# Handshake of the granules that skip the high/low split: how the Scalar and Vector engines pass them on through `hi_ready` and `lo_ready`

A Trainium2 kernel in raw Bass, reviewed for correctness before it was run.

## The reference

~~~python
import jax, jax.numpy as jnp
from jax import lax
import numpy as np
D_MODEL = 2048
BATCH = 1
SEQ = 256
DEPTH = 2
N_MIXERS = 2
NORM_EPS = 1e-6
ATT_HEADS = 16
ATT_HEAD_DIM = D_MODEL // ATT_HEADS
ATT_WIDTH = ATT_HEADS * ATT_HEAD_DIM
MOBA_BLOCK = 256
MOBA_TOPK = 3
MOBA_QCHUNK = 16
ROPE_THETA = 10000.0
MLSTM_HEADS = 8
MLSTM_V_WIDTH = 2 * D_MODEL
MLSTM_V_DIM = MLSTM_V_WIDTH // MLSTM_HEADS
MLSTM_QK_DIM = MLSTM_V_DIM // 2
MLSTM_QK_WIDTH = MLSTM_HEADS * MLSTM_QK_DIM
MLSTM_CONV = 4
MLSTM_CHUNK = 64
MLSTM_IN_WIDTH = 2 * MLSTM_QK_WIDTH + 3 * MLSTM_V_WIDTH + 2 * MLSTM_HEADS
kernel_name = "hybrid_moba_mlstm_adaln"
def rms_norm(x, w):
    xf = x.astype(jnp.float32)
    y = xf * lax.rsqrt(jnp.mean(xf * xf, axis=-1, keepdims=True) + NORM_EPS)
    return (y * w.astype(jnp.float32)).astype(x.dtype)
def rope(x):
    S, D = x.shape[1], x.shape[-1]
    half = D // 2
    inv = ROPE_THETA ** (-jnp.arange(half, dtype=jnp.float32) / half)
    ang = jnp.arange(S, dtype=jnp.float32)[:, None] * inv[None, :]
    cos = jnp.cos(ang)[None, :, None, :]
    sin = jnp.sin(ang)[None, :, None, :]
    xf = x.astype(jnp.float32)
    x1, x2 = xf[..., :half], xf[..., half:]
    return jnp.concatenate([x1 * cos - x2 * sin, x2 * cos + x1 * sin], axis=-1).astype(x.dtype)
def moba_attention(q, k, v):
    B, H, S, D = q.shape
    BS, QC = MOBA_BLOCK, MOBA_QCHUNK
    nb = -(-S // BS)
    pad = nb * BS - S
    kb = jnp.pad(k, ((0, 0), (0, 0), (0, pad), (0, 0))).reshape(B, H, nb, BS, D)
    vb = jnp.pad(v, ((0, 0), (0, 0), (0, pad), (0, 0))).reshape(B, H, nb, BS, D)
    k_mean = jnp.mean(kb.astype(jnp.float32), axis=3)
    q_blk = jnp.arange(S) // BS
    gate = jnp.einsum('bhsd,bhnd->bhsn', q.astype(jnp.float32), k_mean)
    past = jnp.arange(nb)[None, :] < q_blk[:, None]
    gate = jnp.where(past, gate, -jnp.inf)
    topk = min(MOBA_TOPK, nb)
    _, sel = lax.top_k(gate, topk)
    sel_ok = sel < q_blk[:, None]
    nq = S // QC
    scale = D ** -0.5
    def to_chunks(a):
        a = a.reshape(B, H, nq, QC, *a.shape[3:])
        return jnp.moveaxis(a, 2, 0)
    def chunk_fn(args):
        q_c, sel_c, ok_c, c_idx = args
        t0 = c_idx * QC
        blk = t0 // BS
        k_own = lax.dynamic_index_in_dim(kb, blk, axis=2, keepdims=False)
        v_own = lax.dynamic_index_in_dim(vb, blk, axis=2, keepdims=False)
        s_own = jnp.einsum('bhqd,bhkd->bhqk', q_c, k_own).astype(jnp.float32) * scale
        q_pos = t0 + jnp.arange(QC)
        k_pos = blk * BS + jnp.arange(BS)
        s_own = jnp.where(k_pos[None, :] <= q_pos[:, None], s_own, -jnp.inf)
        flat = sel_c.reshape(B, H, QC * topk)[:, :, :, None, None]
        k_sel = jnp.take_along_axis(kb, flat, axis=2).reshape(B, H, QC, topk, BS, D)
        v_sel = jnp.take_along_axis(vb, flat, axis=2).reshape(B, H, QC, topk, BS, D)
        s_sel = jnp.einsum('bhqd,bhqrkd->bhqrk', q_c, k_sel).astype(jnp.float32) * scale
        s_sel = jnp.where(ok_c[..., None], s_sel, -jnp.inf).reshape(B, H, QC, topk * BS)
        p = jax.nn.softmax(jnp.concatenate([s_own, s_sel], axis=-1), axis=-1)
        p_own = p[..., :BS].astype(v.dtype)
        p_sel = p[..., BS:].reshape(B, H, QC, topk, BS).astype(v.dtype)
        return (jnp.einsum('bhqk,bhkd->bhqd', p_own, v_own)
                + jnp.einsum('bhqrk,bhqrkd->bhqd', p_sel, v_sel))
    out = lax.map(chunk_fn, (to_chunks(q), to_chunks(sel), to_chunks(sel_ok), jnp.arange(nq)))
    return jnp.moveaxis(out, 0, 2).reshape(B, H, S, D)
def moba_branch(h, w_in, q_norm_w, k_norm_w, w_out):
    B, S, _ = h.shape
    proj = h @ w_in
    q, k, v, z = jnp.split(proj, 4, axis=-1)
    shp = (B, S, ATT_HEADS, ATT_HEAD_DIM)
    q = rope(rms_norm(q.reshape(shp), q_norm_w))
    k = rope(rms_norm(k.reshape(shp), k_norm_w))
    v = v.reshape(shp)
    o = moba_attention(q.transpose(0, 2, 1, 3), k.transpose(0, 2, 1, 3), v.transpose(0, 2, 1, 3))
    o = o.transpose(0, 2, 1, 3).reshape(B, S, ATT_WIDTH)
    return (o * jax.nn.silu(z)) @ w_out
def causal_depthwise_conv(x, w):
    K, C = w.shape
    return lax.conv_general_dilated(
        x, w[:, None, :].astype(x.dtype), window_strides=(1,), padding=[(K - 1, 0)],
        dimension_numbers=('NWC', 'WIO', 'NWC'), feature_group_count=C)
def mlstm_chunkwise(q, k, v, i_pre, f_pre):
    B, H, S, dk = q.shape
    dv = v.shape[-1]
    L = MLSTM_CHUNK
    nc = S // L
    q = q.astype(jnp.float32)
    k = k.astype(jnp.float32) * (dk ** -0.5)
    v = v.astype(jnp.float32)
    log_f = jax.nn.log_sigmoid(f_pre.astype(jnp.float32))
    i_pre = i_pre.astype(jnp.float32)
    def chunks(a):
        return jnp.moveaxis(a.reshape(B, H, nc, L, *a.shape[3:]), 2, 0)
    causal = jnp.tril(jnp.ones((L, L), dtype=bool))
    def step(carry, xs):
        C, n, m = carry
        qc, kc, vc, ic, lfc = xs
        b = jnp.cumsum(lfc, axis=-1)
        log_inter = b + m[..., None]
        log_D = b[..., :, None] - b[..., None, :] + ic[..., None, :]
        log_D = jnp.where(causal, log_D, -jnp.inf)
        m_t = jnp.maximum(log_inter, jnp.max(log_D, axis=-1))
        w_inter = jnp.exp(log_inter - m_t)
        s_qk = jnp.einsum('bhtd,bhsd->bhts', qc, kc) * jnp.exp(log_D - m_t[..., None])
        num = (w_inter[..., None] * jnp.einsum('bhtd,bhde->bhte', qc, C)
               + jnp.einsum('bhts,bhse->bhte', s_qk, vc))
        den = w_inter * jnp.einsum('bhtd,bhd->bht', qc, n) + jnp.sum(s_qk, axis=-1)
        h = num / jnp.maximum(jnp.abs(den), jnp.exp(-m_t))[..., None]
        b_L = b[..., -1]
        log_s = b_L[..., None] - b + ic
        m_new = jnp.maximum(b_L + m, jnp.max(log_s, axis=-1))
        decay = jnp.exp(b_L + m - m_new)
        ws = jnp.exp(log_s - m_new[..., None])
        C_new = decay[..., None, None] * C + jnp.einsum('bhs,bhsd,bhse->bhde', ws, kc, vc)
        n_new = decay[..., None] * n + jnp.einsum('bhs,bhsd->bhd', ws, kc)
        return (C_new, n_new, m_new), h
    init = (jnp.zeros((B, H, dk, dv), jnp.float32), jnp.zeros((B, H, dk), jnp.float32),
            jnp.zeros((B, H), jnp.float32))
    _, hs = lax.scan(step, init, (chunks(q), chunks(k), chunks(v), chunks(i_pre), chunks(log_f)))
    return jnp.moveaxis(hs, 0, 2).reshape(B, H, S, dv)
def mlstm_branch(h, w_in, gate_b, conv_w, norm_w, w_out):
    B, S, _ = h.shape
    H, dk, dv = MLSTM_HEADS, MLSTM_QK_DIM, MLSTM_V_DIM
    proj = h @ w_in
    o1 = 2 * MLSTM_QK_WIDTH
    o2 = o1 + MLSTM_V_WIDTH
    o3 = o2 + MLSTM_V_WIDTH
    o4 = o3 + MLSTM_V_WIDTH
    qk = jax.nn.silu(causal_depthwise_conv(proj[..., :o1], conv_w))
    q = qk[..., :MLSTM_QK_WIDTH].reshape(B, S, H, dk).transpose(0, 2, 1, 3)
    k = qk[..., MLSTM_QK_WIDTH:].reshape(B, S, H, dk).transpose(0, 2, 1, 3)
    v = proj[..., o1:o2].reshape(B, S, H, dv).transpose(0, 2, 1, 3)
    o_gate = jax.nn.sigmoid(proj[..., o2:o3])
    z = proj[..., o3:o4]
    gates = proj[..., o4:].astype(jnp.float32) + gate_b.astype(jnp.float32)
    i_pre = gates[..., :H].transpose(0, 2, 1)
    f_pre = gates[..., H:].transpose(0, 2, 1)
    hc = mlstm_chunkwise(q, k, v, i_pre, f_pre)
    hc = hc.transpose(0, 2, 1, 3).astype(h.dtype)
    hn = rms_norm(hc, norm_w.reshape(H, dv)).reshape(B, S, MLSTM_V_WIDTH)
    return (hn * o_gate * jax.nn.silu(z)) @ w_out
def setup_inputs(seed: int = 0) -> dict:
    key = jax.random.key(seed)
    ks = jax.random.split(key, 16)
    d = D_MODEL
    n_att = (DEPTH + 1) // 2
    n_ml = DEPTH // 2
    nrm = jax.random.normal
    x = nrm(ks[0], (BATCH, SEQ, d), jnp.float32)
    c = nrm(ks[1], (BATCH, d), jnp.float32)
    norm_w = 1.0 + 0.02 * nrm(ks[2], (DEPTH, d), jnp.float32)
    ada_w = nrm(ks[3], (DEPTH, d, 3 * d), jnp.float32) * d ** -0.5
    ada_b = 0.02 * nrm(ks[4], (DEPTH, 3 * d), jnp.float32)
    att_w_in = nrm(ks[5], (n_att, d, 4 * ATT_WIDTH), jnp.float32) * d ** -0.5
    att_q_norm = 1.0 + 0.02 * nrm(ks[6], (n_att, ATT_HEAD_DIM), jnp.float32)
    att_k_norm = 1.0 + 0.02 * nrm(ks[7], (n_att, ATT_HEAD_DIM), jnp.float32)
    att_w_out = nrm(ks[8], (n_att, ATT_WIDTH, d), jnp.float32) * ATT_WIDTH ** -0.5
    mlstm_w_in = nrm(ks[9], (n_ml, d, MLSTM_IN_WIDTH), jnp.float32) * d ** -0.5
    i_bias = 0.1 * nrm(ks[10], (n_ml, MLSTM_HEADS), jnp.float32)
    f_bias = 3.0 + 3.0 * jax.random.uniform(ks[11], (n_ml, MLSTM_HEADS), jnp.float32)
    mlstm_gate_b = jnp.concatenate([i_bias, f_bias], axis=-1)
    mlstm_conv_w = nrm(ks[12], (n_ml, MLSTM_CONV, 2 * MLSTM_QK_WIDTH), jnp.float32) * MLSTM_CONV ** -0.5
    mlstm_norm_w = 1.0 + 0.02 * nrm(ks[13], (n_ml, MLSTM_V_WIDTH), jnp.float32)
    mlstm_w_out = nrm(ks[14], (n_ml, MLSTM_V_WIDTH, d), jnp.float32) * MLSTM_V_WIDTH ** -0.5
    return {"x": x, "c": c, "norm_w": norm_w, "ada_w": ada_w, "ada_b": ada_b,
            "att_w_in": att_w_in, "att_q_norm": att_q_norm, "att_k_norm": att_k_norm,
            "att_w_out": att_w_out, "mlstm_w_in": mlstm_w_in, "mlstm_gate_b": mlstm_gate_b,
            "mlstm_conv_w": mlstm_conv_w, "mlstm_norm_w": mlstm_norm_w, "mlstm_w_out": mlstm_w_out}
def reference(x, c, norm_w, ada_w, ada_b, att_w_in, att_q_norm, att_k_norm, att_w_out,
              mlstm_w_in, mlstm_gate_b, mlstm_conv_w, mlstm_norm_w, mlstm_w_out):
    cond = jax.nn.silu(c)
    for layer in range(DEPTH):
        mod = cond @ ada_w[layer] + ada_b[layer]
        shift, scale, gate = jnp.split(mod, 3, axis=-1)
        h = rms_norm(x, norm_w[layer]) * (1.0 + scale[:, None, :]) + shift[:, None, :]
        j = layer // N_MIXERS
        if layer % N_MIXERS == 0:
            y = moba_branch(h, att_w_in[j], att_q_norm[j], att_k_norm[j], att_w_out[j])
        else:
            y = mlstm_branch(h, mlstm_w_in[j], mlstm_gate_b[j], mlstm_conv_w[j],
                             mlstm_norm_w[j], mlstm_w_out[j])
        x = x + gate[:, None, :] * y
    return x
_drawn_inputs = setup_inputs
def setup_inputs(seed=0):
    import zlib
    import numpy as np
    out = dict(_drawn_inputs(seed))
    spreads = {}
    factors = {'norm_w': 6.063, 'att_q_norm': 8.0, 'att_k_norm': 8.0, 'mlstm_norm_w': 8.0}
    for name, (base, spread) in spreads.items():
        noise = np.random.default_rng([zlib.crc32(name.encode()), seed]).standard_normal(out[name].shape)
        drawn = base * np.exp(spread * noise) if base else spread * noise
        out[name] = __import__('jax').numpy.asarray(drawn.astype(out[name].dtype))
    for name, factor in factors.items():
        out[name] = (out[name] * factor).astype(out[name].dtype)
    return out
~~~

## The kernel before

This version failed with a semaphore race:

~~~text
SemaphoreRace: Activation (I-1524) increments semaphore 114:hi_ready from 10 to 11 and is not ordered after DVE (I-3212)'s wait for it >= 9, which can be met by Activation (I-1518) (incremented it to 9) and also by this update: on hardware the wait may pass after either.
~~~

Parts that the change does not touch are left out, as marked.

~~~python
from contextlib import ExitStack
import concourse.bass as bass
from concourse import mybir
ALU = mybir.AluOpType
ACT = mybir.ActivationFunctionType
AX = mybir.AxisListType
F32 = mybir.dt.float32
F32R = mybir.dt.float32r
BF16 = mybir.dt.bfloat16
P = 128
D = 2048
SEQ = 256
NT = SEQ // P
KT = D // P
EPS = 1e-6
H0, HD = 16, 128
G0 = 4
HG = H0 // G0
H1, DK, DV = 8, 256, 512
QK1 = H1 * DK
VW1 = H1 * DV
TAPS = 4
SCALE0 = float(HD) ** -0.5
SCALE1 = float(DK) ** -0.5
MASKED = -1e36
NC = 512
KG = 2
UNIT = KT // KG
BODY = 5 * UNIT
HEAD = 4 * UNIT
LEAD = 5
ADA_SLOTS = 4
ADA_START = 8
CHUNKS = D // NC
Q_, K_, V_, Z_, O_ = range(5)
def unit0(u, g, places):
    return [(u, g, r) for r in places]
BLOCKS0 = [
    [(Q_, 0, 0), (K_, 0, 0)] + unit0(Z_, 0, (0, 1)) + [(Q_, 0, 1)] + unit0(Z_, 1, (0, 1)) + [(K_, 0, 1)]
    + unit0(Z_, 2, (0, 1)) + [(V_, 0, 0), (V_, 0, 1)] + unit0(V_, 1, (0, 1)),
    [(Q_, 0, 2), (K_, 0, 2)] + unit0(Z_, 0, (2, 3)) + [(V_, 0, 2)] + unit0(Z_, 1, (2, 3))
    + [(Q_, 0, 3), (K_, 0, 3), (V_, 0, 3)],
    unit0(Z_, 2, range(2, 6)) + [(Q_, 0, 4)] + unit0(V_, 1, range(2, 6)) + [(K_, 0, 4)] + unit0(Z_, 0, (4, 5))
    + [(Q_, 0, 5), (K_, 0, 5), (V_, 0, 4), (V_, 0, 5)],
    unit0(Q_, 0, (6, 7)) + unit0(K_, 0, (6, 7)) + unit0(V_, 0, (6, 7)) + unit0(Z_, 0, (6, 7))
    + unit0(Z_, 1, range(4, 8)) + unit0(Z_, 2, (6, 7)) + unit0(V_, 1, (6, 7)),
]
START = sum(len(b) for b in BLOCKS0)
GROUP0 = [0, START, START + 3 * UNIT, START + 7 * UNIT]
LAST0 = GROUP0[G0 - 1] + BODY
def order0():
    out = [g for b in BLOCKS0 for g in b]
    for g in range(1, G0):
        out += [(u, g, r) for u in ((Q_, K_), (Q_, K_, V_), (Q_, K_, V_, Z_))[g - 1] for r in range(UNIT)]
        out += [(O_, g - 1, r) for r in range(UNIT)]
    return out + [(O_, G0 - 1, r) for r in range(UNIT)]
ORDER0 = order0()
NG0 = len(ORDER0)
PLAIN = [c for c in range(START) if ORDER0[c][:2] == (V_, 0) and ORDER0[c][2] < 6]
IN0 = 12
def in_parts(u, g):
    return (u == Z_ and g < G0 - 1) or (u == V_ and g == 1)
GATE_STEP, F_ROW = 24, 64
GATE_M = F_ROW + H1
GATE_W = GATE_STEP * (KT - 1) + GATE_M
C_ID, C_TRI, C_MASK, C_COS, C_SIN = 0, P, 3 * P, 4 * P, 4 * P + NT * HD
C_ALL = 4 * P + 2 * NT * HD
def build(nc, x, c, norm_w, ada_w, ada_b, att_w_in, att_q_norm, att_k_norm, att_w_out,
          mlstm_w_in, mlstm_gate_b, mlstm_conv_w, mlstm_norm_w, mlstm_w_out, consts, out):
    w_in0 = att_w_in[0].rearrange("(t p) n -> p t n", p=P)
    w_out0 = att_w_out[0].rearrange("(t p) n -> p t n", p=P)
    w_in1 = mlstm_w_in[0].rearrange("(t p) n -> p t n", p=P)
    w_out1 = mlstm_w_out[0].rearrange("(t p) n -> p t n", p=P)
    ada = [ada_w[l].rearrange("(t p) (s n) -> p t s n", p=P, n=D) for l in range(2)]
    ada_rows = ada_b.rearrange("l (s n) -> l s n", n=D)
    x_v = x[0].rearrange("(t p) n -> p t n", p=P)
    out_v = out[0].rearrange("(t p) n -> p t n", p=P)
    ctx = ExitStack()
    with ctx:
        def sb(name, shape, dt=F32):
            return ctx.enter_context(nc.sbuf_tensor(name, shape, dt))
        raw = sb("raw", [P, LEAD, KG * NC])
        w_hi = sb("w_hi", [P, LEAD, KG * NC], F32R)
        w_lo = sb("w_lo", [P, LEAD, KG * NC], F32R)
        h_hi = sb("h_hi", [P, KT, SEQ], F32R)
        h_lo = sb("h_lo", [P, KT, SEQ], F32R)
        with ExitStack() as opening_only:
            ada_more = opening_only.enter_context(nc.sbuf_tensor("ada_more", [P, 2, 2, NC], F32))
        y_hi = sb("y_hi", [P, 4, SEQ], F32R)
        y_lo = sb("y_lo", [P, 4, SEQ], F32R)
        stream = sb("stream", [P, NT, D])
        ada_raw = sb("ada_raw", [P, ADA_SLOTS, 2, NC])
        ada_acc = sb("ada_acc", [P, 2, 2, NC])
        ada_bias = sb("ada_bias", [P, 2, NC])
        gate = sb("gate", [P, D])
        scale_c = sb("scale_c", [P, 2, KT])
        shift_c = sb("shift_c", [P, 2, KT])
        cond = sb("cond", [P, KT])
        const = sb("const", [P, C_COS])
        mask_b = sb("mask_b", [P, P], BF16)
        ident_b = sb("ident_b", [P, P], BF16)
        ones = sb("ones", [P, P])
        neg_half = sb("neg_half", [P, 16])
        eps_c = sb("eps_c", [P, 16])
        per_hd = sb("per_hd", [P, 16])
        per_dv = sb("per_dv", [P, NT])
        norm_c = sb("norm_c", [P, 2 * KT])
        vnorm_c = sb("vnorm_c", [P, VW1 // P])
        conv_c = sb("conv_c", [P, 2 * QK1 // P, TAPS])
        with ExitStack() as layer0_only:
            rope_a, rope_b = (layer0_only.enter_context(nc.sbuf_tensor(n, [P, 2, NT, HD], F32))
                              for n in ("rope_a", "rope_b"))
        v1_lo = sb("v1_lo", [P, NT, NC], F32R)
        gate_w = sb("gate_w", [P, KT, 2 * H1])
        gate_hi = sb("gate_hi", [P, GATE_W], F32R)
        gate_lo = sb("gate_lo", [P, GATE_W], F32R)
        gate_b = sb("gate_b", [P, 1])
        a_dram = nc.dram_tensor("a_scratch", (H1, SEQ), F32, kind="Internal").ap()
        stat = sb("stat", [P, 112])
        with ExitStack() as shared_space:
            work = shared_space.enter_context(nc.sbuf_tensor("work", [P, 9728 + 4 * (SEQ + 3)], F32))
        sb("work_cv", [P, 1024])
        v1_hi = sb("v1_hi", [P, NT, NC], F32R)
        sb("work_gates", [P, 5888 - 2048])
        pT1_hi = sb("pT1_hi", [P, 3 * P], F32R)
        sb("work_decays", [P, 9344 - 6272])
        pT1_lo = sb("pT1_lo", [P, 3 * P], F32R)
        sb("work_rest", [P, 4 * (SEQ + 3)])
        def part(a, n, pat=None, **kw):
            v = work[:, a:a + n]
            return v.rearrange(pat, **kw) if pat else v
        xn = part(0, 4096, "p (t n) -> p t n", t=NT)
        conv_rows = raw[:].rearrange("p l n -> p (l n)")[0:TAPS, 0:2 * QK1]
        qk_norm = part(8192, 256, "p (s d) -> p s d", s=2)
        trig = part(8448, 512, "p (s t d) -> p s t d", s=2, t=NT)
        rows_c = work[0:KT, 8960:9088]
        rows_n = work[0:2 * KT, 9088:9216]
        rows_v = work[0:VW1 // P, 9216:9344]
        h_full = part(4096, 1024, "p (b n) -> p b n", b=2)
        h_whole = part(0, 4096, "p (q n) -> p q n", q=UNIT)
        def h_of(layer, q):
            return h_full[:, q % 2] if layer else h_whole[:, q]
        qk_in = part(0, 2048, "p (s t h d) -> p s t h d", s=2, t=NT, h=HG)
        qkT = part(0, 2048, "p (h s t) -> p h s t", h=HG, s=2)
        rot = part(2048, 2048, "p (s t h d) -> p s t h d", s=2, t=NT, h=HG)
        pT0 = part(2048, 1536, "p (h n) -> p h n", h=HG)
        swapped = part(4096, 1024, "p (t h d) -> p t h d", t=NT, h=HG)
        v0 = part(5120, 1024, "p (t n) -> p t n", t=NT)
        p0 = part(7168, 1536, "p (h n) -> p h n", h=HG)
        dump0 = part(7168, 1024, "p (t h d) -> p t h d", t=NT, h=HG)
        y0 = part(8704, 1024, "p (t n) -> p t n", t=NT)
        z_work = part(6144, 1024, "p (t n) -> p t n", t=NT)
        z0 = [z_work, gate[:, 0:NT * NC].rearrange("p (t n) -> p t n", t=NT),
              gate[:, NT * NC:2 * NT * NC].rearrange("p (t n) -> p t n", t=NT), z_work]
        v_pad = part(9728, 1024, "p (t n) -> p t n", t=NT)
        v_of = [v0, v_pad, v0, v0]
        parts = [z0[0], z0[1], z0[2], v_pad]
        xnT = stream[:].rearrange("p t n -> p (t n)").rearrange("p (k s) -> p k s", s=SEQ)
        cv = part(0, 1024, "p (j t) -> p j t", j=4)
        o1 = part(2048, 1024, "p (t n) -> p t n", t=NT)
        z1 = part(3072, 1024, "p (t n) -> p t n", t=NT)
        y1 = part(4096, 1024, "p (t n) -> p t n", t=NT)
        decay = part(5120, 384)
        p1 = part(5504, 384)
        a_bc = part(6272, H1 * 384, "p (h n) -> p h n", h=H1)
        qk_tok = y1
        qk_pad = part(9728, 4 * (SEQ + 3), "p (j t) -> p j t", j=4)
        i_row = work[0:H1, 2048:2304]
        f_row = work[0:H1, 2304:2560]
# ... lines 170 to 204 left out
        both = [ctx.enter_context(nc.psum_tensor(f"proj{a}", [P, NT, NC], F32)) for a in range(2)]
        mixes = [ctx.enter_context(nc.psum_tensor(f"mix{a}", [P, 2, NC], F32)) for a in range(2)]
        proj = [[both[a][:, t, :] for t in range(NT)] for a in range(2)]
        mix = [mixes[i // 2][:, i % 2, :] for i in range(4)]
        def sem(name):
            return ctx.enter_context(nc.semaphore(name))
# ... lines 211 to 214 left out
        cond_ready, rows_out, masks_ready, rope_table = (sem(n) for n in (
            "cond_ready", "rows_out", "masks_ready", "rope_table"))
        pad_zeroed, half_set, hi_ready, lo_ready = (sem(n) for n in (
            "pad_zeroed", "half_set", "hi_ready", "lo_ready"))
        granule_used, ada_tile, ada_bias_in, ada_summed = (sem(n) for n in (
            "granule_used", "ada_tile", "ada_bias_in", "ada_summed"))
# ... lines 221 to 256 left out
        raw_in = [ctx.enter_context(nc.semaphore(f"raw_in{i}")) for i in range(LEAD)]
        ada_in = [ctx.enter_context(nc.semaphore(f"ada_in{i}")) for i in range(ADA_START)]
# ... lines 259 to 272 left out
        MOD, GATE = 0, 1
        ADA_LATE = 4 * KT
        ADA_GATE0 = ADA_LATE + 4 * KT
        ADA_GATE1 = ADA_GATE0 + 2 * KT
        SUM_AFTER = {10: 1, 21: 2, 36: 3}
        SUM_MOD1 = {70: 4, 87: 5, 95: 6, 110: 7}
        Z_COPIES = ((0, 3), (1, 6), (2, 9), (3, 13))
        Z_ADDS = ((0, 17, z_copied, 1), (1, 20, z_copied, 2), (2, 27, z_copied, 3), (3, 32, z_copied, 4),
                  (0, 35, z_added, 1), (0, 47, z_added, 5), (1, 51, z_added, 2), (2, 53, z_added, 3),
                  (3, 55, z_added, 4))
        X_AFTER = {3: [0, 1], 4: [2, 3]}
        X_AGAIN = 147
# ... lines 285 to 320 left out
        def load_raw(sp, it, c, src):
            wait(sp, lo_ready, number(it, c) - LEAD + 1)
            sp.dma_start(raw[:, c % LEAD, :].rearrange("p (t n) -> p t n", t=KG), src
                         ).then_inc(raw_in[c % LEAD], 16)
# ... lines 325 to 332 left out
        def load_in1(sp, h, it, c, i):
            u, t0 = i // UNIT, KG * (i % UNIT)
            if u == 0:
                wait(sp, lo_ready, number(it, c) - LEAD + 1)
                dst = raw[:, c % LEAD, :].rearrange("p (t j n) -> p t j n", t=KG, j=2)
                for j in range(2):
# ... lines 339 to 361 left out
                sp.dma_start(bias, ada_rows[layer:layer + 1, cols[0], cols[1]]).then_inc(ada_bias_in, 16)
            wait(sp, ada_tile, n + 1 - (ADA_START if n < ADA_LATE + ADA_SLOTS else ADA_SLOTS))
            dst = ada_slot[slot_of(n)]
            if kind == GATE:
                dst = dst.rearrange("p s n -> p (s n)")
            sp.dma_start(dst, ada[layer][:, n % KT, cols[0], cols[1]]).then_inc(ada_in[slot_of(n)], 16)
        def sp_group1(sp, it, at={}):
            for i in range(BODY):
                if i < HEAD:
                    load_in1(sp, it + 1, it, NG0 + HEAD + i, i)
                else:
                    load_out(sp, w_out1, it, it, NG0 + HEAD + i, i - HEAD)
                for a in at.get(i - LEAD, []):
                    load_ada(sp, ADA_GATE1 + KT + a)
        def sp_program(sp):
            sp.dma_start(rows_c, c[0].rearrange("(t p) -> t p", p=P)).then_inc(c_in, 16)
            sp.dma_start(const[:], consts[:, 0:C_COS]).then_inc(consts_in, 16)
            sp.dma_start(rows_n, norm_w.rearrange("l (t p) -> (l t) p", p=P)).then_inc(c_in, 16)
            sp.wait_ge(bias_zeroed, 1)
            for n in range(KT):
                load_ada(sp, n)
                if n == 3:
                    sp.dma_start(rows_v, mlstm_norm_w[0].rearrange("(t p) -> t p", p=P)).then_inc(rows_in, 16)
                    sp.dma_start(conv_rows, mlstm_conv_w[0]).then_inc(rows_in, 16)
                for q in X_AFTER.get(n, []):
                    sp.dma_start(stream[:, :, q * NC:(q + 1) * NC], x_v[:, :, q * NC:(q + 1) * NC]).then_inc(x_in, 16)
            sp.wait_ge(conv_turned, 1)
            for i in range(-LEAD, NG0 - LEAD):
                load0(sp, i + LEAD)
                for n in TAKES0.get(i, []):
                    load_ada(sp, n)
                if i == 20:
                    sp.dma_start(trig, consts[:, C_COS:C_ALL].rearrange("p (s t d) -> p s t d", s=2, t=NT)
                                 ).then_inc(norms_in, 16)
                    for j, w in enumerate((att_q_norm, att_k_norm)):
                        sp.dma_start(qk_norm[:, j, :], w[0:1, :].to_broadcast([P, HD])).then_inc(norms_in, 16)
                if i == START:
                    for j, row in enumerate((0, F_ROW)):
                        sp.dma_start(gate_b[row:row + H1, :],
                                     mlstm_gate_b[0, j * H1:(j + 1) * H1].rearrange("(h o) -> h o", o=1)
                                     ).then_inc(gates_in, 16)
                    sp.dma_start(gate_w[:], w_in1[:, :, 2 * QK1 + 3 * VW1:]).then_inc(gates_in, 16)
                if i == X_AGAIN:
                    sp.wait_ge(ada_tile, ADA_GATE1)
                    for q in range(CHUNKS):
                        sp.dma_start(ada_raw[:, q], x_v[:, :, q * NC:(q + 1) * NC]).then_inc(x_again, 16)
            for i in range(HEAD):
                load_in1(sp, 0, 0, NG0 + i, i)
                for a in AT_GATE1[0].get(i - LEAD, []):
                    if a == 0:
                        sp.wait_ge(x1_chunk, CHUNKS)
                    load_ada(sp, ADA_GATE1 + a)
            sp_group1(sp, 0, AT_GATE1[1])
            with sp.Fori(1, H1 - 2) as it:
                sp_group1(sp, it)
            sp_group1(sp, H1 - 2)
            base = NG0 + HEAD + (H1 - 1) * BODY
            for q in range(UNIT):
                load_out(sp, w_out1, H1 - 1, 0, base + q, q)
            for q in range(CHUNKS):
                sp.wait_ge(out_evac, 2 + CHUNKS * (G0 + H1 - 1) + q + 1)
                sp.dma_start(out_v[:, :, q * NC:(q + 1) * NC], stream[:, :, q * NC:(q + 1) * NC]
                             ).then_inc(stored, 16)
            sp.wait_ge(stored, 16 * CHUNKS)
        def plain(it, c):
            return isinstance(it, int) and it == 0 and c in PLAIN
        def hi(act, it, c):
            if plain(it, c):
                act.wait_ge(raw_in[c % LEAD], fills(it, c) * 16)
                wait(act, granule_used, number(it, c) - LEAD + 1)
                act.sem_inc(hi_ready, 1)
                return
            act.wait_ge(raw_in[c % LEAD], fills(it, c) * 16)
            wait(act, granule_used, number(it, c) - LEAD + 1)
            act.activation(w_hi[:, c % LEAD, :], raw[:, c % LEAD, :], ACT.Copy).then_inc(hi_ready, 1)
        def squares(act, layer, q):
            if layer == 0:
                act.wait_ge(x_in, 16 * CHUNKS)
            else:
                act.wait_ge(x1_chunk, q + 1)
            for t in range(1 if layer and q == CHUNKS - 1 else NT):
                act.activation(xn[:, t, q * NC:(q + 1) * NC], stream[:, t, q * NC:(q + 1) * NC],
                               ACT.Square, scale=float(D) ** -0.5, accum_out=xsq[:, t, q:q + 1]
                               ).then_inc(xsq_ready, 1)
        def norm_act(act, layer):
            act.wait_ge(xrs_step, layer + 1)
            for q in range(CHUNKS):
                if layer == 1 and q > 1:
                    h_make(act, 1, 2 * (q - 2))
                    h_make(act, 1, 2 * (q - 2) + 1)
                act.activation(xn[:, 0, q * NC:(q + 1) * NC], stream[:, 0, q * NC:(q + 1) * NC],
                               ACT.Copy, scale=xrs[:, 0:1]).then_inc(xn_act, 1)
        def turn_bank(layer, q):
            return mix[q % 4] if layer or q < 4 else proj[q // 2 % 2][q % 2]
        def xnT_evac(act, q):
            act.wait_ge(ht_done, q + 1)
            act.activation(xnT[:, 2 * q:2 * q + 2, :].rearrange("p k s -> p (k s)"), turn_bank(0, q)[:], ACT.Copy
                           ).then_inc(xnT_act, 1)
        def by_both(layer, q):
            return q % 2 == 1 if layer else q == 0
        def h_make(act, layer, q):
            act.wait_ge(mod_out, q // 2 + 1 if layer == 0 else 2 * CHUNKS)
            if layer:
                act.wait_ge(ht_done, UNIT + q + 1)
            else:
                act.wait_ge(xnT_act, q + 1)
            wait(act, h_ready, UNIT * layer + q - 1)
            for k in range(2):
                kt = 2 * q + k
                src = turn_bank(layer, q)[:, k * SEQ:(k + 1) * SEQ] if layer else xnT[:, kt, :]
                op = act.activation(h_hi[:, kt, :], src, ACT.Identity, scale=scale_c[:, layer, kt:kt + 1],
                                    bias=shift_c[:, layer, kt:kt + 1])
                if by_both(layer, q):
                    op.then_inc(h_act, 1)
                    continue
                act.activation(h_of(layer, q)[:, k * SEQ:(k + 1) * SEQ], src, ACT.Identity,
                               scale=scale_c[:, layer, kt:kt + 1],
                               bias=shift_c[:, layer, kt:kt + 1]).then_inc(h_act, 1)
        def z_copy(act, j, c):
            act.wait_ge(granule_used, c + 1)
            act.activation(parts[j], mixes[1][:], ACT.Copy).then_inc(z_copied, 1)
        def z_silu(act):
            for g in range(G0 - 1):
                act.wait_ge(z_added, 6 + g)
                act.activation(z0[g], z0[g], ACT.Silu).then_inc(z_ready, 1)
        def q_evac(act, g, c):
            wait(act, s0_done, g)
            qk_evac(act, g, 0, c)
        def qk_evac(act, g, u, c):
            act.wait_ge(granule_used, c + 1)
            ps = pair0(u, g, UNIT - 1)
            act.activation(qk_in[:, u].rearrange("p t h d -> p t (h d)"), ps[:], ACT.Copy)
            wait(act, in_evac, in0(g, u) - 1)
            for t in range(NT):
                for h in range(HG):
                    i = (u * NT + t) * HG + h
                    op = act.activation(dump0[:, t, h], ps[:, t, h * HD:(h + 1) * HD],
                                        ACT.Square, accum_out=qk_ss[:, i:i + 1])
            op.then_inc(in_evac, 1)
        def vz_evac(act, g, u, c, dst, func=ACT.Copy):
            act.wait_ge(granule_used, c + 1)
            act.activation(dst, pair0(u, g, UNIT - 1)[:], func).then_inc(in_evac, 1)
        def copy_evac(act, u, end, dst, func=ACT.Copy):
            act.wait_ge(granule_used, end)
            act.activation(dst, both[u % 2][:], func).then_inc(in_evac, 1)
        def qkT_evac(act, g):
            act.wait_ge(qkt_done, g + 1)
            for i in range(2):
                op = act.activation(qkT[:, 2 * i:2 * i + 2].rearrange("p h s t -> p h (s t)"), mixes[i][:], ACT.Copy)
            op.then_inc(qkT_ready, 1)
        def exp0(act, g):
# ... lines 513 to 520 left out
        def pT0_evac(act, g):
            act.wait_ge(pt0_done, g + 1)
            for i in range(2):
                op = act.activation(pT0[:, 2 * i:2 * i + 2, :], mixes[i][:, :, 0:3 * P], ACT.Copy)
            op.then_inc(pT0_ready, 1)
        def y_hi_act(act, n, scales=None, y_hi=y_hi[:]):
            act.wait_ge(yt_done, n + 1)
            if scales is None:
                op = act.activation(y_hi.rearrange("p (a f) s -> p a (f s)", a=2), mixes[1][:], ACT.Copy)
            else:
                for f in range(4):
                    op = act.activation(y_hi[:, f, :], mix[2 + f // 2][:, (f % 2) * SEQ:(f % 2 + 1) * SEQ], ACT.Copy,
                                        scale=vnorm_c[:, bass.ds(scales * 4 + f, 1)])
            op.then_inc(y_hi_ready, 1)
        def gate_evac(act, bank, b):
            act.wait_ge(gate_summed, b + 1)
            act.activation(gate[:, (b % CHUNKS) * NC:(b % CHUNKS + 1) * NC], mix[bank][:], ACT.Copy
                           ).then_inc(gate_out, 1)
        def qk_copy(act, h, end):
            act.wait_ge(granule_used, end)
            act.activation(qk_tok, both[0][:], ACT.Copy).then_inc(in_evac, 1)
        def conv_in(act, h):
            act.wait_ge(qk_turned, h + 1)
            act.activation(qk_pad[:, :, TAPS - 1:], mixes[1][:].rearrange("p b (j t) -> p (b j) t", j=2), ACT.Copy
                           ).then_inc(qk_padded, 1)
        def silu_qk(act, h):
# ... lines 547 to 558 left out
        def pT1_evac(act, h):
            act.wait_ge(pt1_done, h + 1)
            act.activation(pT1_hi[:], mix[1][:, 0:3 * P], ACT.Copy).then_inc(pT1_hi_ready, 1)
        def v1_evac(act, h, end):
            act.wait_ge(granule_used, end)
            act.activation(v1_hi[:], both[1][:], ACT.Copy).then_inc(v1_hi_ready, 1)
        def squares1(act, h):
            act.wait_ge(pv1_done, h + 1)
# ... lines 567 to 580 left out
                    31: [lambda: copy_evac(act, 3, end(3), z1, ACT.Silu)]}
        def run(eng, prepare, it, base, n, tasks, start=0, first={}):
            for i in range(start, n):
                for task in first.get(i, []):
                    task()
                prepare(eng, it, base + i + LEAD)
                for task in tasks.get(i, []):
                    task()
        def merged(*tables):
            out = {}
            for t in tables:
                for i, tasks in t.items():
                    out.setdefault(i, []).extend(tasks)
            return out
        def gate_tasks(fn, places, b0):
            return {p: [lambda j=j, bank=bank: fn(bank, b0 + j)] for j, (p, bank) in enumerate(places)}
        def act_program(act):
            act.wait_ge(consts_in, 16)
            act.activation(mask_b[:], const[:, C_MASK:C_MASK + P], ACT.Copy)
            act.activation(ident_b[:], ident, ACT.Copy).then_inc(masks_ready, 1)
            act.wait_ge(rows_turned, 1)
            act.activation(cond[:], proj[1][0][:, 0:KT], ACT.Silu).then_inc(cond_ready, 1)
            for q in range(CHUNKS):
                squares(act, 0, q)
            norm_act(act, 0)
            for q in range(UNIT):
                xnT_evac(act, q)
            layer0 = merged(
                {-5: [lambda: h_make(act, 0, 0)], -4: [lambda: h_make(act, 0, 1)]},
                {i: [lambda b=b: h_make(act, 0, 2 * b), lambda b=b: h_make(act, 0, 2 * b + 1)]
                 for i, b in SUM_AFTER.items()},
                {41: [lambda: q_evac(act, 0, 41)], 43: [lambda: qk_evac(act, 0, 1, 43)],
                 45: [lambda: vz_evac(act, 0, V_, 45, v0)], 51: [lambda: qkT_evac(act, 0)],
                 54: [lambda: exp0(act, 0)], 58: [lambda: pT0_evac(act, 0)], 60: [lambda: z_silu(act)],
                 65: [lambda: y_hi_act(act, 0)], 68: [lambda: gates_hi(act)]},
                *[{GROUP0[g] + 7: [lambda g=g: q_evac(act, g, GROUP0[g] + 7)],
                   GROUP0[g] + 15: [lambda g=g: qk_evac(act, g, 1, GROUP0[g] + 15)],
                   GROUP0[g] + late0(g) + 20: [lambda g=g: qkT_evac(act, g)],
                   GROUP0[g] + late0(g) + 23: ([] if g == 1 else [lambda g=g: vz_evac(act, g, V_, GROUP0[g] + 23, v0)])
                   + [lambda g=g: exp0(act, g)],
                   GROUP0[g] + late0(g) + 27: [lambda g=g: pT0_evac(act, g)]} for g in range(1, G0)],
                {GROUP0[1] + 35: [lambda: y_hi_act(act, 1)], GROUP0[2] + 34: [lambda: y_hi_act(act, 2)],
                 GROUP0[3] + 31: [lambda: vz_evac(act, 3, Z_, GROUP0[3] + 31, z0[3], ACT.Silu)],
                 GROUP0[3] + 34: [lambda: y_hi_act(act, 3, None, y_hi_last)]},
                {LAST0 + 2 * q + 3: [lambda q=q: squares(act, 1, q)] for q in range(CHUNKS - 1)},
                gate_tasks(lambda bank, b: gate_evac(act, bank, b), SUM_GATE0, 0))
            run(act, hi, 0, 0, NG0, layer0, -LEAD, {i: [lambda j=j, i=i: z_copy(act, j, i)] for j, i in Z_COPIES})
            squares(act, 1, CHUNKS - 1)
            norm_act(act, 1)
            for q in range(4, UNIT):
                h_make(act, 1, q)
            run(act, hi, 0, NG0, HEAD, merged(
                {8: [lambda: gates_evac(act), lambda: gates_log(act)], 12: [lambda: floor_exp(act)]},
                act_group1(act, 0, 0, NG0),
                gate_tasks(lambda bank, b: gate_evac(act, bank, b), SUM_GATE1, CHUNKS)))
            run(act, hi, 0, NG0 + HEAD, BODY, merged(
                {1: [lambda: y_hi_act(act, G0, 0)]}, act_group1(act, 1, 0, NG0 + HEAD),
                gate_tasks(lambda bank, b: gate_evac(act, bank, b), SUM_GATE1, CHUNKS + 2)))
            with act.Fori(1, H1 - 2) as it:
                run(act, hi, it, NG0 + HEAD, BODY, merged(
                    {1: [lambda: y_hi_act(act, it + G0, it)]}, act_group1(act, it + 1, it, NG0 + HEAD)))
            it = H1 - 2
            run(act, hi, it, NG0 + HEAD, BODY, merged(
                {1: [lambda: y_hi_act(act, it + G0, it)],
                 34: [lambda: y_hi_act(act, G0 + H1 - 1, H1 - 1, y_hi_last)]},
                act_group1(act, H1 - 1, it, NG0 + HEAD)))
            run(act, hi, 0, NG0 + HEAD + (H1 - 1) * BODY, UNIT - LEAD, {})
        def lo(dve, it, c):
            dve.wait_ge(hi_ready, number(it, c) + 1)
            if plain(it, c):
                dve.sem_inc(lo_ready, 1)
                return
            dve.tensor_tensor(w_lo[:, c % LEAD, :], raw[:, c % LEAD, :], w_hi[:, c % LEAD, :].bitcast(F32),
                              ALU.subtract).then_inc(lo_ready, 1)
        def take_ada(dve, n):
            dve.wait_ge(ada_in[slot_of(n)], slot_fills(n) * 16)
            t, flat = n % KT, "p s n -> p (s n)"
            w, sum_ = ada_slot[slot_of(n)].rearrange(flat), ada_acc[:, n // KT % 2].rearrange(flat)
            if t:
                dve.wait_ge(ada_tile, n)
                other = sum_
            else:
                if n >= ADA_GATE1:
                    dve.wait_ge(gate_summed, 2 * ((n - ADA_GATE1) // KT + 1))
                else:
                    wait(dve, ada_summed, n // KT - 1)
                dve.wait_ge(ada_bias_in, (n // KT + 1) * 16)
                other = ada_bias[:].rearrange(flat)
            dve.scalar_tensor_tensor(out=sum_, in0=w, scalar=cond[:, t:t + 1], in1=other,
                                     op0=ALU.mult, op1=ALU.add).then_inc(ada_tile, 1)
        def mod_evac(dve, bank, k, layer, b):
            dve.wait_ge(ada_summed, k + 1)
            at = slice(b * 4 + layer * KT, b * 4 + layer * KT + 4)
            dve.tensor_copy(shift_flat[:, at], mix[bank][:, 0:4])
            dve.scalar_tensor_tensor(out=scale_flat[:, at], in0=mix[bank][:, 4:8], scalar=1.0, in1=norm_c[:, at],
                                     op0=ALU.add, op1=ALU.mult).then_inc(mod_out, 1)
        def z_add(dve, j, c, sem_, value):
            dve.wait_ge(granule_used, c + 1)
            dve.wait_ge(sem_, value)
            dve.tensor_tensor(parts[j], pair0(*ORDER0[c])[:], parts[j], ALU.add).then_inc(z_added, 1)
        def norm_sum(dve, layer):
            dve.wait_ge(xsq_ready, NT * CHUNKS * (layer + 1) - layer)
            if layer:
                dve.wait_ge(xsq_dve, 1)
            dve.wait_ge(half_set, 1)
            dve.tensor_reduce(xss, xsq, AX.X, ALU.add).then_inc(xss_ready, 1)
        def norm_scale(dve, layer):
            dve.wait_ge(xrs_step, layer + 1)
            for q in range(CHUNKS):
                if layer == 1 and q > 1:
                    h_rest(dve, 1, 2 * (q - 2))
                    h_rest(dve, 1, 2 * (q - 2) + 1)
                dve.tensor_scalar(xn[:, 1, q * NC:(q + 1) * NC], stream[:, 1, q * NC:(q + 1) * NC],
                                  xrs[:, 1:2], None, ALU.mult).then_inc(xn_dve, 1)
        def h_rest(dve, layer, q):
            if by_both(layer, q):
                if layer:
                    dve.wait_ge(ht_done, UNIT + q + 1)
                else:
                    dve.wait_ge(mod_out, 1)
                    dve.wait_ge(xnT_act, q + 1)
                for k in range(2):
                    kt = 2 * q + k
                    src = turn_bank(1, q)[:, k * SEQ:(k + 1) * SEQ] if layer else xnT[:, kt, :]
                    if layer:
                        dve.wait_ge(h_act, KT + 2 * (q + 1))
                    op = dve.tensor_scalar(h_of(layer, q)[:, k * SEQ:(k + 1) * SEQ], src,
                                           scale_c[:, layer, kt:kt + 1], shift_c[:, layer, kt:kt + 1], ALU.mult, ALU.add)
                op.then_inc(h_full_ready, 1)
                dve.wait_ge(h_full_ready, layer + layer * (q // 2) + 1)
            dve.wait_ge(h_act, KT * layer + 2 * (q + 1))
            dve.tensor_tensor(h_lo[:, 2 * q:2 * q + 2, :].rearrange("p k t -> p (k t)"), h_of(layer, q),
                              h_hi[:, 2 * q:2 * q + 2, :].rearrange("p k t -> p (k t)").bitcast(F32),
                              ALU.subtract).then_inc(h_ready, 1)
        def rope_tables(dve):
            dve.wait_ge(norms_in, 48)
            half = HD // 2
            for i in range(2):
                for t in range(NT):
                    dve.tensor_tensor(rope_a[:, i, t, :], trig[:, 0, t, :], qk_norm[:, i, :], ALU.mult)
                    dve.tensor_tensor(rope_b[:, i, t, 0:half], trig[:, 1, t, 0:half], qk_norm[:, i, half:HD], ALU.mult)
# ... lines 722 to 883 left out
        def gates_hi(act):
            act.wait_ge(gates_in, 48)
            act.wait_ge(gate_zeroed, 2)
            for i in range(2):
                for hi_part, w in zip(gate_part(gate_hi, i), gate_raw(i)):
                    op = act.activation(hi_part, w, ACT.Copy)
            op.then_inc(gate_hi_ready, 1)
        def gates_lo(dve):
# ... lines 892 to 905 left out
        def floor_exp(act):
            act.wait_ge(m_done, 1)
            act.activation(neg_m_flat, mix[2][:, 0:16], ACT.Copy, scale=-1.0).then_inc(neg_m_ready, 1)
            act.activation(floor_m[:].rearrange("p t h -> p (t h)"), mix[2][:, 16:32], ACT.Exp, scale=-1.0
                           ).then_inc(floor_ready, 1)
# ... lines 911 to 1013 left out
        def gpsimd_program(pool):
# ... lines 1015 to 1017 left out
            pool.memset(gate_lo[:].bitcast(F32), 0.0).then_inc(gate_zeroed, 1)
            pool.memset(eps_c[:], EPS)
            pool.memset(per_hd[:], 1.0 / HD)
            pool.memset(per_dv[:], 1.0 / DV)
# ... lines 1022 to 1031 left out
            pool.wait_ge(out_evac, 2)
            pool.sem_inc(stream_zeroed, 1)
            for g in range(G0):
                pool.wait_ge(in_evac, in0(g, 1))
                pool.tensor_tensor(qk_rs, qk_ss, per_hd[:], ALU.mult).then_inc(qk_rs_step, 1)
                pool.wait_ge(qk_rs_step, 3 * g + 1)
                pool.tensor_tensor(qk_rs, qk_rs, eps_c[:], ALU.add).then_inc(qk_rs_step, 1)
                pool.wait_ge(qk_rs_step, 3 * g + 2)
                pool.tensor_tensor(qk_rs, qk_rs, neg_half[:, 0:16], ALU.pow).then_inc(qk_rs_step, 1)
# ... lines 1041 to 1048 left out
            with pool.Fori(0, H1) as h:
# ... lines 1050 to 1052 left out
                for n, (operand, op) in enumerate(((ss1, ALU.mult), (per_dv[:], ALU.mult),
                                                   (eps_c[:, 0:NT], ALU.add), (neg_half[:, 0:NT], ALU.pow))):
                    pool.wait_ge(coef_step, 6 * h + (n + 1))
                    pool.tensor_tensor(t1, t1, operand, op).then_inc(coef_step, 1)
# ... lines 1057 to 1068 left out
        def granule0(pe, c):
            u, g, r = ORDER0[c]
            pe.wait_ge(lo_ready, c + 1)
            ps = pair0(u, g, r)
            if c in PLAIN:
# ... lines 1074 to 1116 left out
        def granule_in(pe, it, c, u, r, banks=None):
            pe.wait_ge(lo_ready, number(it, c) + 1)
            for k in range(KG):
                kt = KG * r + k
# ... lines 1121 to 1125 left out
        def granule_out(pe, o, it, c, q, n=None, y_hi=y_hi, y_lo=y_lo, ps=None):
            j = q // 2
            pe.wait_ge(lo_ready, number(it, c) + 1)
            if q == 0:
                pe.wait_ge(y_lo_ready, o + 1)
# ... lines 1131 to 1379 left out
_INS = ["x", "c", "norm_w", "ada_w", "ada_b", "att_w_in", "att_q_norm", "att_k_norm", "att_w_out",
# ... lines 1381 to 1397 left out
def kernel(**inputs):
# ... lines 1399 to 1404 left out
    args = [nc.dram_tensor(n, a.shape, mybir.dt.from_np(a.dtype), kind="ExternalInput").ap()
            for n, a in arrays.items()]
    out = nc.dram_tensor("out_0", (1, SEQ, D), F32, kind="ExternalOutput").ap()
# ... lines 1408 to 1411 left out
~~~

## The change

Six granules of layer 0 (`PLAIN`) are used without being split into high and low parts, yet must still be counted in `hi_ready` and `lo_ready`. The earlier version counted them with bare `sem_inc` calls, which were not ordered with the engine work still in flight. This version attaches each count to a tiny engine instruction: a one-column activation into a new tile `passed` on ScalarE, and a one-column copy within `passed` on VectorE. The increments then complete in the same order as those of the ordinary split instructions.

~~~diff
--- before.py
+++ after.py
@@ -95,8 +95,9 @@
         gate = sb("gate", [P, D])
         scale_c = sb("scale_c", [P, 2, KT])
         shift_c = sb("shift_c", [P, 2, KT])
         cond = sb("cond", [P, KT])
+        passed = sb("passed", [P, 2])
         const = sb("const", [P, C_COS])
         mask_b = sb("mask_b", [P, P], BF16)
         ident_b = sb("ident_b", [P, P], BF16)
         ones = sb("ones", [P, P])
@@ -428,9 +429,9 @@
         def hi(act, it, c):
             if plain(it, c):
                 act.wait_ge(raw_in[c % LEAD], fills(it, c) * 16)
                 wait(act, granule_used, number(it, c) - LEAD + 1)
-                act.sem_inc(hi_ready, 1)
+                act.activation(passed[:, 0:1], eps_c[:, 0:1], ACT.Copy).then_inc(hi_ready, 1)
                 return
             act.wait_ge(raw_in[c % LEAD], fills(it, c) * 16)
             wait(act, granule_used, number(it, c) - LEAD + 1)
             act.activation(w_hi[:, c % LEAD, :], raw[:, c % LEAD, :], ACT.Copy).then_inc(hi_ready, 1)
@@ -647,9 +648,9 @@
             run(act, hi, 0, NG0 + HEAD + (H1 - 1) * BODY, UNIT - LEAD, {})
         def lo(dve, it, c):
             dve.wait_ge(hi_ready, number(it, c) + 1)
             if plain(it, c):
-                dve.sem_inc(lo_ready, 1)
+                dve.tensor_copy(passed[:, 1:2], passed[:, 0:1]).then_inc(lo_ready, 1)
                 return
             dve.tensor_tensor(w_lo[:, c % LEAD, :], raw[:, c % LEAD, :], w_hi[:, c % LEAD, :].bitcast(F32),
                               ALU.subtract).then_inc(lo_ready, 1)
         def take_ada(dve, n):
~~~

## The check

The check is the build for the chip, then a run in the instruction-level simulator with its race detector on. The run must end, and the outputs must be finite and agree with the reference within bounds. The ways it can end:

A. it passes
B. a data race: two accesses to the same memory (SBUF, PSUM or DRAM) that nothing orders, a PSUM bank conflict among them
C. a semaphore race: a wait that different increments can meet, or an increment or clear that is not ordered with a wait and can change what the wait sees
D. deadlock or hang: instructions wait on each other for ever, whether the build finds the cycle, the simulator stops, or the run times out
E. NaN or inf turns up in an output or on the way
F. wrong values: finite, but they differ from the reference by more than the check allows
G. a read of memory that was never written or still holds another tile's data, or an access out of bounds
H. the build refuses the kernel: no space, an operand or instruction that the hardware rules do not allow, or a check of the builder such as low-precision accumulation
I. the chip stops the program with an error

## The review, before the run

**Which granules are affected.** Counting through `BLOCKS0`, `V_` of group 0 with place below 6 falls at c = 10, 11, 18, 23, 38 and 39. So `PLAIN` holds two adjacent pairs, 10/11 and 38/39.

**The reported semaphore race.** Every increment of `hi_ready` now comes from a ScalarE activation and every increment of `lo_ready` from a VectorE instruction. Each engine finishes in order, so 11 cannot appear before 9 and 10. The PSUM page of the Trainium skill gives the same rule: put the increment on the engine instruction, because sequencer instructions do not wait for completion. The counts are unchanged, one per granule, so no wait loses its increment and no new cycle arises.

**`passed[:, 0:1]`, write then read.** ScalarE writes it in `hi`. VectorE reads it in `lo` after `dve.wait_ge(hi_ready, number(it, c) + 1)`. This direction is ordered.

**`passed[:, 0:1]`, read then next write.** There is one column for all six granules, so `hi` of the next plain granule overwrites what `lo` of the previous one reads. `lo(10)` may start once `hi_ready` is 11. `hi(11)` waits for two things:
- `granule_used` >= 11 - 5 + 1 = 7. TensorE reaches that after granule 6, which needed only `lo_ready` >= 7.
- `raw_in[1]` for granule 11. That load was issued after `wait(sp, lo_ready, number(it, c) - LEAD + 1)`, again 7.

Both prove only that `lo(6)` is done. Between the two on ScalarE stands only `z_copy(act, 1, 6)`, which also waits for `granule_used` >= 7. The first SP or TensorE waits that need `lo(10)` are the load of granule 15 and granule 10 itself, and `hi(11)` depends on neither.

Nothing therefore orders VectorE's read in `lo(10)` before ScalarE's write in `hi(11)`. Pair 38/39 is the same: `hi(39)` waits for 35, while the read in `lo(38)` raises `lo_ready` to 39.

The other neighbours are safe. `hi(18)` needs `granule_used` >= 14, hence `lo(13)`. `hi(23)` needs 19, hence `lo(18)`. `hi(38)` needs 34. Ordinary granules do not have the problem because `w_hi` rotates over `LEAD` slots.

The stored value is always `EPS`, so no result changes. A detector that works from ordering will still report the pair of accesses.

**`eps_c` as source.** GpSimd writes it with `pool.memset(eps_c[:], EPS)`, which carries no increment. ScalarE reads it at c = 10, after `act.wait_ge(xrs_step, layer + 1)`. If a GpSimd instruction after the memset produces `xrs_step`, the read is ordered through it. The lines that would show this are left out. It is a second possible data race, of the same kind.

**`passed[:, 1:2]`.** VectorE alone writes it and nobody reads it. Repeated writes stay on one in-order engine.

**Raw slots of plain granules.** Their reuse is still gated by `lo_ready` and `granule_used` for the load, and by `granule_used` before the next `hi`. The change moves neither.

**Space.** The visible tiles total about 212,090 bytes per partition, against about 208 KiB usable. The new tile adds 8 bytes before padding. Tiles in omitted lines make this tight, but a refusal is unlikely. The overlays of `work`, `rope_a` and `ada_more` keep their relative offsets.

**Shapes, dtypes, numerics.** All operands are `[P, 1]` F32 in SBUF. `passed` is written before it is read, and no value feeds the outputs.

**Least trust:** the single column `passed[:, 0:1]` across granules 10 and 11.

A 7%, B 83%, C 4%, D 1%, E 0.5%, F 1%, G 1%, H 2%, I 0.5%

Forecast: B

## The result

The version failed with a data race.

~~~text
RaceCondition: Single-core race (core 0)
WRITE(passed) without proper synchronization with prior op READ(passed) which is DVE instruction #53, but this WRITE is only synchronized with DVE instructions through #44.
Prior Instruction I-3222 : DVE TensorCopy wait:S[hi_ready]>=11 out=[dt.float32@passed_set+1:[[2, 128], [1, 1]]] in=[dt.float32@passed_set:[[2, 128], [1, 1]]]  update:S[lo_ready]++1
Current Instruction I-1529 : ACT Activation wait:S[granule_used]>=7 out=[dt.float32@passed_set:[[2, 128], [1, 1]]] in=[dt.float32@eps_c_set:[[16, 128], [1, 1]], 0, 1, 0] func=ActivationFunctionType.Copy  update:S[hi_ready]++1
~~~

## The repair

A later version passed the same check. Against the failing version:

~~~diff
--- before.py
+++ after.py
@@ -90,19 +90,19 @@
         y_lo = sb("y_lo", [P, 4, SEQ], F32R)
         stream = sb("stream", [P, NT, D])
         ada_raw = sb("ada_raw", [P, ADA_SLOTS, 2, NC])
         ada_acc = sb("ada_acc", [P, 2, 2, NC])
         ada_bias = sb("ada_bias", [P, 2, NC])
         gate = sb("gate", [P, D])
         scale_c = sb("scale_c", [P, 2, KT])
         shift_c = sb("shift_c", [P, 2, KT])
         cond = sb("cond", [P, KT])
-        passed = sb("passed", [P, 2])
+        passed = sb("passed", [P, 2 * len(PLAIN)])
         const = sb("const", [P, C_COS])
         mask_b = sb("mask_b", [P, P], BF16)
         ident_b = sb("ident_b", [P, P], BF16)
         ones = sb("ones", [P, P])
         neg_half = sb("neg_half", [P, 16])
         eps_c = sb("eps_c", [P, 16])
         per_hd = sb("per_hd", [P, 16])
         per_dv = sb("per_dv", [P, NT])
         norm_c = sb("norm_c", [P, 2 * KT])
@@ -424,19 +424,19 @@
                 sp.dma_start(out_v[:, :, q * NC:(q + 1) * NC], stream[:, :, q * NC:(q + 1) * NC]
                              ).then_inc(stored, 16)
             sp.wait_ge(stored, 16 * CHUNKS)
         def plain(it, c):
             return isinstance(it, int) and it == 0 and c in PLAIN
         def hi(act, it, c):
             if plain(it, c):
                 act.wait_ge(raw_in[c % LEAD], fills(it, c) * 16)
                 wait(act, granule_used, number(it, c) - LEAD + 1)
-                act.activation(passed[:, 0:1], eps_c[:, 0:1], ACT.Copy).then_inc(hi_ready, 1)
+                act.activation(passed[:, PLAIN.index(c):PLAIN.index(c) + 1], cond[:, 0:1], ACT.Copy).then_inc(hi_ready, 1)
                 return
             act.wait_ge(raw_in[c % LEAD], fills(it, c) * 16)
             wait(act, granule_used, number(it, c) - LEAD + 1)
             act.activation(w_hi[:, c % LEAD, :], raw[:, c % LEAD, :], ACT.Copy).then_inc(hi_ready, 1)
         def squares(act, layer, q):
             if layer == 0:
                 act.wait_ge(x_in, 16 * CHUNKS)
             else:
                 act.wait_ge(x1_chunk, q + 1)
@@ -643,19 +643,19 @@
             it = H1 - 2
             run(act, hi, it, NG0 + HEAD, BODY, merged(
                 {1: [lambda: y_hi_act(act, it + G0, it)],
                  34: [lambda: y_hi_act(act, G0 + H1 - 1, H1 - 1, y_hi_last)]},
                 act_group1(act, H1 - 1, it, NG0 + HEAD)))
             run(act, hi, 0, NG0 + HEAD + (H1 - 1) * BODY, UNIT - LEAD, {})
         def lo(dve, it, c):
             dve.wait_ge(hi_ready, number(it, c) + 1)
             if plain(it, c):
-                dve.tensor_copy(passed[:, 1:2], passed[:, 0:1]).then_inc(lo_ready, 1)
+                dve.tensor_copy(passed[:, PLAIN.index(c) + len(PLAIN):PLAIN.index(c) + len(PLAIN) + 1], cond[:, 0:1]).then_inc(lo_ready, 1)
                 return
             dve.tensor_tensor(w_lo[:, c % LEAD, :], raw[:, c % LEAD, :], w_hi[:, c % LEAD, :].bitcast(F32),
                               ALU.subtract).then_inc(lo_ready, 1)
         def take_ada(dve, n):
             dve.wait_ge(ada_in[slot_of(n)], slot_fills(n) * 16)
             t, flat = n % KT, "p s n -> p (s n)"
             w, sum_ = ada_slot[slot_of(n)].rearrange(flat), ada_acc[:, n // KT % 2].rearrange(flat)
             if t:
                 dve.wait_ge(ada_tile, n)
~~~

## Which parts matter

Each of these was run through the same check:

- only the part of the repair at lines 99 to 99 (from `passed = sb("passed", [P, 2])`) of the failing version: failed with a data race, as before
- only the part of the repair at lines 433 to 433 (from `act.activation(passed[:, 0:1], eps_c[:, 0:1], ACT.Copy).then_inc(hi_re`) of the failing version: was refused by the build ("IndexError: slice (Some(2), Some(3), None) for dimension 1 is out of range [0, 2] for [128, 2] /   line 1371, in _: act_program(act) /   line 628, in act_program: run(act, hi, 0, 0, NG0, layer0, -LEAD, {i: [lambda j=j, i=i: z_copy(act, j, i)] for j, i in Z_COPIES})")
- only the part of the repair at lines 652 to 652 (from `dve.tensor_copy(passed[:, 1:2], passed[:, 0:1]).then_inc(lo_ready, 1)`) of the failing version: was refused by the build ("IndexError: slice (Some(6), Some(7), None) for dimension 1 is out of range [0, 2] for [128, 2] /   line 1374, in _: dve_program(dve) /   line 977, in dve_program: run(dve, lo, 0, 0, NG0 - LEAD, layer0, -LEAD, sums)")
- the repair without its part at lines 99 to 99 (from `passed = sb("passed", [P, 2])`) of the failing version: was refused by the build ("IndexError: slice (Some(2), Some(3), None) for dimension 1 is out of range [0, 2] for [128, 2] /   line 1371, in _: act_program(act) /   line 628, in act_program: run(act, hi, 0, 0, NG0, layer0, -LEAD, {i: [lambda j=j, i=i: z_copy(act, j, i)] for j, i in Z_COPIES})")
- the repair without its part at lines 433 to 433 (from `act.activation(passed[:, 0:1], eps_c[:, 0:1], ACT.Copy).then_inc(hi_re`) of the failing version: failed with a data race ("RaceCondition: Single-core race (core 0) / WRITE(passed) without proper synchronization with prior op WRITE(passed) which is Activation instruction #41, but this WRITE is only synchronized with Activation instructions through #38. / Prior Instruction I-1524 : ACT Activation wait:S[granule_used]>=6 out=[dt.float32@passed_set:[[12, 128], [1, 1]]] in=[dt.float32@eps_c_set:[[16, 128], [1, 1]], 0, 1, 0] func=ActivationFunctionType.Copy  update:S[hi_ready]++1")
- the repair without its part at lines 652 to 652 (from `dve.tensor_copy(passed[:, 1:2], passed[:, 0:1]).then_inc(lo_ready, 1)`) of the failing version: failed with a data race ("RaceCondition: Single-core race (core 0) / WRITE(passed) without proper synchronization with prior op WRITE(passed) which is DVE instruction #53, but this WRITE is only synchronized with DVE instructions through #44. / Prior Instruction I-3222 : DVE TensorCopy wait:S[hi_ready]>=11 out=[dt.float32@passed_set+1:[[12, 128], [1, 1]]] in=[dt.float32@passed_set:[[12, 128], [1, 1]]]  update:S[lo_ready]++1")

## Why

**The fault.** The change gives all six `PLAIN` granules the same column, in two lines:
- `act.activation(passed[:, 0:1], eps_c[:, 0:1], ACT.Copy).then_inc(hi_ready, 1)` writes it.
- `dve.tensor_copy(passed[:, 1:2], passed[:, 0:1]).then_inc(lo_ready, 1)` reads it and writes a second shared column.

The waits in `hi` and the load look back `LEAD` = 5 granules. That suits `w_hi`, `w_lo` and `raw`, which have `LEAD` slots. A single column needs a look-back of one.

**How the message arises.** Counting `BLOCKS0` gives `PLAIN` = 10, 11, 18, 23, 38, 39.
- I-3222 waits for `hi_ready` >= 11, so it is `lo` of granule 10. It reads column 0.
- I-1529 waits for `granule_used` >= 7 = 11 - 5 + 1, so it is `hi` of granule 11. It overwrites column 0.
- Seven used granules imply `lo_ready` >= 7, that is `lo` of granule 6. The load into raw slot 1 for granule 11 waits for the same 7.

Nothing makes `hi(11)` wait for `lo(10)`. The tool expresses this as a read at DVE #53 against synchronisation only through #44. Other DVE work lies in omitted lines, so #44 cannot be matched to an instruction by count. Granules 38 and 39 repeat the pattern; 18 and 23, five apart, are covered.

**A second conflict in the same lines.** With the VectorE part repaired and the ScalarE line left alone, nobody reads `passed` any more, yet the check still fails. The prior operation is I-1524, a ScalarE write waiting for `granule_used` >= 6, hence `hi(10)`. Only ScalarE writes column 0 in that variant, so the detector also objects to these two writes of one location by ScalarE, where no wait before the second proves the first complete.

**The repair.** All three parts are needed in the form given.
- `passed` grows to 12 columns. Alone this changes nothing; without it the other parts index out of range and the build refuses.
- The ScalarE line gives each granule its own column, 0 to 5. Without it, the write-after-write above remains.
- The VectorE line reads `cond` instead of `passed` and writes columns 6 to 11. Without it, the check reports a conflict with `lo(10)`'s write to column 1. In that variant both `hi(11)` (column `PLAIN.index(11)` = 1) and `lo(11)` write column 1 later. The printed text does not say which one was caught.

After the repair every column is written once and never read. No ordering is needed between accesses to `passed`, so the conflict is removed, not hidden. The handshake and its counts are unchanged.

**What is not settled.** The change of source from `eps_c` to `cond` was not tested apart from the columns. In the failing run `hi(10)` read `eps_c` earlier on the same engine, and the reported race was on `passed`. That suggests the `eps_c` read was not a problem, without proving it. Keeping VectorE's read of `passed` but with one column per granule and separate output columns should also be ordered, through `hi_ready`; not run.

## On a chip

Probably no harm on a chip: once the memset of `eps_c` has landed, every write to `passed[:, 0:1]` stores the same `EPS`, and nothing reads `passed[:, 1:2]`, so either order leaves the same bytes and the semaphore counts do not change. This rests on the code alone; the failing version was not run on a chip.

## The review in hindsight

The forecast was right. The step that decided it was computing the wait of `hi(11)`: "`granule_used` >= 11 - 5 + 1 = 7", which proves only `lo(6)`, and checking that the raw load gives nothing more. The tool names that same pair, with waits of 7 and 11.

There is one real flaw. For `passed[:, 1:2]` the review closed the question with "Repeated writes stay on one in-order engine." It assumed that program order on one engine satisfies the detector. The run without the ScalarE part shows a report for two ScalarE writes to column 0. The review therefore missed that `hi(10)` and `hi(11)` also conflict as write after write, and it closed VectorE's column on the same unchecked ground. In the code, `hi(11)`'s waits prove neither VectorE's read in `lo(10)` nor ScalarE's own write in `hi(10)` complete.

The doubt about `eps_c` was kept open at proper weight; the reported race did not involve it.

## What to carry to other kernels

When a dummy instruction is added to carry a semaphore increment, its scratch operands are real memory and need the same ordering as any buffer. Compare the look-back of the waits with the number of slots: a wait that proves work five steps back does not protect a location reused one step later. Program order on ScalarE is not enough for the detector, which reported two unsynchronised writes by ScalarE to one column; the Vector engine page of the Trainium skill likewise warns that a dependent read on the same engine can be stale without a semaphore. Giving each use its own location, written once and never read, removed the conflict here.
